# A change to a kernel

A Trainium2 kernel in Tile. Each change is traced through the code before it is run; then its result is given, and at the end why.

## The inputs

From the reference program:

~~~python
D_MODEL = 2048
BATCH = 1
SEQ = 256
DEPTH = 2
HEAD_DIM = 128
MIX_WIDTH = D_MODEL
ATTN_HEADS = (MIX_WIDTH // 2) // HEAD_DIM
ATTN_WIDTH = ATTN_HEADS * HEAD_DIM
GMLP_WIDTH = MIX_WIDTH - ATTN_WIDTH
GMLP_GROUPS = 8
GMLP_GROUP_DIM = GMLP_WIDTH // GMLP_GROUPS
CHUNK = 128
DILATED_BRANCHES = ((128, 1), (512, 4), (2048, 16))
ROPE_THETA = 10000.0
D_FF = 4 * D_MODEL
NORM_EPS = 1e-6
LN_EPS = 1e-5
IN_WIDTH = 3 * ATTN_WIDTH + 2 * GMLP_WIDTH
kernel_name = "hybrid_dilated_attn_gmlp_trunk"
_drawn_inputs = setup_inputs
def setup_inputs(seed: int = 0) -> dict:
    key = jax.random.key(seed)
    ks = jax.random.split(key, 13)
    f32 = jnp.float32
    nrm = lambda k, shape, s: jax.random.normal(k, shape, f32) * s
    return {
        "x": nrm(ks[0], (BATCH, SEQ, D_MODEL), 1.0),
        "norm1_g": 1.0 + nrm(ks[1], (DEPTH, D_MODEL), 0.02),
        "w_in": nrm(ks[2], (DEPTH, D_MODEL, IN_WIDTH), D_MODEL ** -0.5),
        "gmlp_ln_g": 1.0 + nrm(ks[3], (DEPTH, GMLP_GROUPS, GMLP_GROUP_DIM), 0.02),
        "gmlp_ln_b": nrm(ks[4], (DEPTH, GMLP_GROUPS, GMLP_GROUP_DIM), 0.02),
        "w_spatial": nrm(ks[5], (DEPTH, GMLP_GROUPS, CHUNK, CHUNK), CHUNK ** -0.5),
        "b_spatial": 1.0 + nrm(ks[6], (DEPTH, GMLP_GROUPS, CHUNK), 0.1),
        "w_out": nrm(ks[7], (DEPTH, MIX_WIDTH, D_MODEL), MIX_WIDTH ** -0.5),
        "norm2_g": 1.0 + nrm(ks[8], (DEPTH, D_MODEL), 0.02),
        "w_up": nrm(ks[9], (DEPTH, D_MODEL, D_FF), D_MODEL ** -0.5),
        "w_down": nrm(ks[10], (DEPTH, D_FF, D_MODEL), D_FF ** -0.5),
        "final_g": 1.0 + nrm(ks[11], (D_MODEL,), 0.02),
    }
def setup_inputs(seed=0):
    import zlib
    import numpy as np
    out = dict(_drawn_inputs(seed))
    spreads = {}
    factors = {'norm1_g': 3.218, 'gmlp_ln_g': 7.991, 'gmlp_ln_b': 8.0, 'final_g': 8.41, 'norm2_g': 8.0}
    for name, (base, spread) in spreads.items():
        noise = np.random.default_rng([zlib.crc32(name.encode()), seed]).standard_normal(out[name].shape)
        drawn = base * np.exp(spread * noise) if base else spread * noise
        out[name] = __import__('jax').numpy.asarray(drawn.astype(out[name].dtype))
    for name, factor in factors.items():
        out[name] = (out[name] * factor).astype(out[name].dtype)
    return out
~~~

## The kernel

This version passes the check below.

~~~python
import math
from contextlib import ExitStack
import concourse.bass as bass
import concourse.tile as tile
from concourse import mybir
from concourse._compat import with_exitstack
F32 = mybir.dt.float32
F32R = mybir.dt.float32r
I32 = mybir.dt.int32
AF = mybir.ActivationFunctionType
OP = mybir.AluOpType
AX = mybir.AxisListType
P = 128
D = 2048
S = 256
DEPTH = 2
KC = D // P
NH = 8
AW = NH * P
INW = 5 * AW
DFF = 4 * D
NORM_EPS = 1e-6
LN_EPS = 1e-5
SCALE = P ** -0.5
GC0 = math.sqrt(2.0 / math.pi)
GC1 = GC0 * 0.044715
MAGIC = float(0x5F3759DF)
BRANCHES = ((128, 1), (512, 4), (2048, 16))
NEG = -1.0e30
RAW_BUFS = 4
SUB_BUFS = 7
AHEAD = 5
BUDGET = 1.2
def constants():
    import numpy as np
    half = P // 2
    inv = (10000.0 ** (-np.arange(half, dtype=np.float64) / half)).astype(np.float32)
    ang = (np.arange(S, dtype=np.float32)[:, None] * inv[None, :]).astype(np.float64)
    cos, sin = np.cos(ang).T, np.sin(ang).T
    cos = np.concatenate([cos, cos], 0)
    sin = np.concatenate([-sin, sin], 0)
    d = P + np.arange(P)[:, None] - np.arange(2 * P)[None, :]
    n = np.zeros(d.shape)
    for window, dilation in BRANCHES:
        n += (d >= 0) & (d <= window) & (d % dilation == 0)
    mask = np.where(n > 0, np.log(np.maximum(n, 1)), NEG)
    tri = np.triu(np.ones((P, P)))
    return np.concatenate([cos, sin, mask, tri, np.eye(P)], 1).astype(np.float32)
@with_exitstack
def trunk(ctx: ExitStack, tc: tile.TileContext, layout, xT, consts, gains, w, b_sp, w_sp, out):
    nc = tc.nc
    ctx.enter_context(tc.manual_schedule())
    cp = ctx.enter_context(tc.tile_pool(name="cp", bufs=1))
    wp = ctx.enter_context(tc.tile_pool(name="wp", bufs=1))
    tp = ctx.enter_context(tc.tile_pool(name="tp", bufs=1))
    pacc = ctx.enter_context(tc.tile_pool(name="pacc", bufs=2, space=bass.MemoryType.PSUM))
    paux = ctx.enter_context(tc.tile_pool(name="paux", bufs=4, space=bass.MemoryType.PSUM))
    vec, act, pe = nc.vector, nc.scalar, nc.tensor
    def t32(name, shape, bufs=1, tag=None):
        return tp.tile([P, *shape], F32, name=name, tag=tag or name, bufs=bufs)
    def acc_banks():
        return pacc.tile([P, 2, 512], F32, name="acc", tag="acc")
    def aux_bank():
        return paux.tile([P, 512], F32, name="aux", tag="aux")
    class Sub:
        def __init__(self, *spec):
            self.i = len(layout)
            self.kc, self.n = spec[-2:]
            layout.append(spec)
        def load(self, parts):
            self.raw = wp.tile([P, 1024], F32, name="raw", tag="raw", bufs=RAW_BUFS)
            m = 1024 // parts
            for j in range(parts):
                nc.sync.dma_start(self.raw[:, j * m:(j + 1) * m], w[self.i][:, j * m:(j + 1) * m])
        def split(self, parts):
            hi = wp.tile([P, 1024], F32R, name="hi", tag="hi", bufs=SUB_BUFS)
            lo = wp.tile([P, 1024], F32R, name="lo", tag="lo", bufs=SUB_BUFS)
            m = 1024 // parts
            for j in range(parts):
                r = slice(j * m, (j + 1) * m)
                act.activation(hi[:, r], self.raw[:, r], AF.Copy)
                vec.tensor_tensor(lo[:, r], self.raw[:, r], hi[:, r].bitcast(F32), op=OP.subtract)
            self.hi = hi.rearrange("p (k n) -> p k n", n=self.n)
            self.lo = lo.rearrange("p (k n) -> p k n", n=self.n)
    con = cp.tile([P, 1024], F32, name="con")
    cols = cp.tile([P, (2 * DEPTH + 1) * KC + 2 * DEPTH * NH], F32, name="cols")
    g_all = cols[:, 0:(2 * DEPTH + 1) * KC].rearrange("p (a b) -> p a b", b=KC)
    lnb = cols[:, (2 * DEPTH + 1) * KC:].rearrange("p (a b c) -> p a b c", a=DEPTH, b=2)
    cos, sin = con[:, 0:256], con[:, 256:512]
    mask, tri, ident = con[:, 512:768], con[:, 768:896], con[:, 896:1024]
    ones = cp.tile([P, P], F32, name="ones")
    x = cp.tile([P, KC, S], F32, name="x")
    hs = cp.tile([P, KC, 2, S], F32R, name="hs")
    queue, due = [], []
    now = [0]
    def later(delay, cost, fn):
        queue.append((now[0] + delay, cost, fn))
    def soon(delay, fn):
        due.append((now[0] + delay, fn))
    def run_queue(budget):
        for item in [i for i in due if i[0] <= now[0]]:
            due.remove(item)
            item[1]()
        while queue and queue[0][0] <= now[0] and budget > 0:
            _, cost, fn = queue.pop(0)
            budget -= cost
            fn()
    def run_until(done):
        while not done():
            queue.pop(0)[2]()
    def flush():
        while due:
            due.pop(0)[1]()
        run_until(lambda: not queue)
    class Norm:
        def __init__(self, g):
            self.g = g
            self.acc = []
        def chunks(self, c, n=2):
            for j in range(c, c + n):
                act.activation(hs[:, j, 0, :], x[:, j, :], AF.Copy, scale=g_all[:, self.g, j:j + 1])
                vec.scalar_tensor_tensor(hs[:, j, 1, :], x[:, j, :], g_all[:, self.g, j:j + 1],
                                         hs[:, j, 0, :].bitcast(F32), op0=OP.mult, op1=OP.subtract)
        def square(self, c, alone=False):
            sq = t32("nsq", [2, S], tag="cross", bufs=2) if self.acc else t32("nacc", [2, S])
            act.activation(sq, x[:, c:c + 2, :], AF.Square)
            if not self.acc or alone:
                self.acc.append(sq)
            else:
                vec.tensor_tensor(self.acc[0], self.acc[0], sq, op=OP.add)
        def factor(self):
            ps = aux_bank()
            for tt in range(2):
                n = 0
                for a in self.acc:
                    for j in range(2):
                        n += 1
                        pe.matmul(ps[:, tt:tt + 1], lhsT=a[:, j, tt * P:(tt + 1) * P], rhs=ones[:, 0:1],
                                  start=(tt == 0 and n == 1), stop=(n == 2 * len(self.acc)), skip_group_check=True)
            self.r = t32("nr", [2])
            rsqrt(vec, self.r, ps[:, 0:2], 1.0 / D, NORM_EPS, [2])
            self.diag = t32("ndiag", [2, P])
            for tt in range(2):
                vec.tensor_scalar(self.diag[:, tt, :], ident, self.r[:, tt:tt + 1], None, op0=OP.mult)
        def spread(self, copy=True):
            self.ps = aux_bank()
            pe.matmul(self.ps[:, 0:S], lhsT=ones, rhs=self.diag.rearrange("p a b -> p (a b)"), start=True, stop=True)
            if not copy:
                return
            self.R = t32("nR", [S])
            act.activation(self.R, self.ps[:, 0:S], AF.Copy)
    def rsqrt(e, y, src, scale, eps, shape):
        tag = "x".join(map(str, shape))
        v = t32("rv", shape, tag=f"rv{tag}")
        t = t32("rt", shape, tag=f"rt{tag}")
        vec.tensor_scalar(v, src, scale, eps, op0=OP.mult, op1=OP.add)
        vec.tensor_scalar(t.bitcast(I32), v.bitcast(I32), 1, None, op0=OP.logical_shift_right)
        e.tensor_scalar(y.bitcast(I32), t.bitcast(I32), -1.0, MAGIC, op0=OP.mult, op1=OP.add)
        for _ in range(3):
            e.tensor_tensor(t, y, y, op=OP.mult)
            e.tensor_tensor(t, t, v, op=OP.mult)
            e.tensor_scalar(t, t, -0.5, 1.5, op0=OP.mult, op1=OP.add)
            e.tensor_tensor(y, y, t, op=OP.mult)
    steps = []
    def transposed(name, l, row0, nk, col0, ncols, moving, after, between=None):
        order = [(c, k) for c in range(0, ncols, 256) for k in range(0, nk, 4)]
        if between:
            h = nk // 8
            order[h:2 * h], order[2 * h:3 * h] = order[2 * h:3 * h], order[h:2 * h]
        accs = {}
        for n, (c, k0) in enumerate(order):
            if between and n == nk // 4:
                mark(between)
            wt = Sub(name, l, row0 + k0 * P, col0 + c, 4, 256)
            def mm(wt=wt, k0=k0, c=c):
                if k0 == 0:
                    accs[c] = acc_banks()
                for cb in range(2):
                    ps = accs[c][:, cb, :]
                    for k in range(4):
                        xs = moving(k0 + k)
                        pe.matmul(ps, lhsT=wt.hi[:, k, cb * P:(cb + 1) * P], rhs=xs.rearrange("p a b -> p (a b)"),
                                  start=(k0 + k == 0), stop=False, skip_group_check=True)
                        pe.matmul(ps[:, S:], lhsT=wt.lo[:, k, cb * P:(cb + 1) * P], rhs=xs[:, 0, :],
                                  start=False, stop=(k0 + k == nk - 1), skip_group_check=True)
            steps.append((wt, mm, (lambda c=c: after(c, accs[c])) if k0 + 4 == nk else None))
    def natural(name, l, col0, ncols, after):
        for c in range(0, ncols, 512):
            acc = [None]
            for k0 in range(0, KC, 2):
                wt = Sub(name, l, k0 * P, col0 + c, 2, 512)
                def mm(wt=wt, k0=k0, acc=acc):
                    if k0 == 0:
                        acc[0] = acc_banks()
                    for k in range(2):
                        for tt in range(2):
                            xh = hs[:, k0 + k, 0, tt * P:(tt + 1) * P]
                            xl = hs[:, k0 + k, 1, tt * P:(tt + 1) * P]
                            hi, lo = wt.hi[:, k, :], wt.lo[:, k, :]
                            ps = acc[0][:, tt, :]
                            pe.matmul(ps, lhsT=xh, rhs=hi, start=(k0 + k == 0), stop=False)
                            pe.matmul(ps, lhsT=xh, rhs=lo, start=False, stop=False)
                            pe.matmul(ps, lhsT=xl, rhs=hi, start=False, stop=(k0 + k == KC - 1))
                steps.append((wt, mm, (lambda c=c, acc=acc: after(c, acc[0])) if k0 + 2 == KC else None))
    def mark(fn):
        steps.append((None, fn, None))
    def from_hs(k):
        return hs[:, k, :, :]
    def from_tiles(tiles, n):
        return lambda k: tiles[k // n][0][:, k % n, :, :]
    def new_half(cell):
        cell[0] = tp.tile([P, NH, 2, S], F32R, name="half", tag="half", bufs=2)
    def gelu(z, u, then):
        act.activation(u, z, AF.Square)
        def inner():
            vec.scalar_tensor_tensor(u, u, GC0 / (4 * GC1), z, op0=OP.add, op1=OP.mult)
            act.activation(u, u, AF.Tanh, scale=8 * GC1)
            soon(1, outer)
        def outer():
            then(u, z)
        soon(1, inner)
    def joined(z, ps, scale=1.0):
        cross = t32("cross", [2, S], bufs=2)
        act.activation(cross, ps[:, :, S:], AF.Copy, scale=scale)
        if scale == 1.0:
            vec.tensor_tensor(z, cross, ps[:, :, 0:S], op=OP.add)
        else:
            vec.scalar_tensor_tensor(z, ps[:, :, 0:S], scale, cross, op0=OP.mult, op1=OP.add)
    def update(norm, c, ps, final, last):
        vec.tensor_tensor(x[:, c:c + 2, :], x[:, c:c + 2, :], ps[:, :, 0:S], op=OP.add)
        vec.tensor_tensor(x[:, c:c + 2, :], x[:, c:c + 2, :], ps[:, :, S:], op=OP.add)
        if final:
            if not last:
                norm.chunks(c)
            norm.square(c, last and c == KC - 2)
    def layer(l, n1, n2, n3, last):
        par = {}
        def start():
            sb = t32("spb", [NH, P])
            nc.scalar.dma_start(sb, bass.AP(tensor=b_sp.tensor, offset=b_sp.offset + l * AW,
                                            ap=[[0, P], [P, NH], [1, P]]))
            ws = tp.tile([P, NH, P], F32, name="wsp", tag="wsp", bufs=1)
            nc.scalar.dma_start(ws, w_sp[l])
            par["spb"], par["wsp"] = sb, ws
            nc.gpsimd.tensor_tensor(ws, ws, tri[:, None, :].to_broadcast([P, NH, P]), op=OP.mult)
            par["vt"] = t32("vt", [2, AW])
            par["heads"] = par["normed"] = 0
        def shift():
            for i in range(2):
                ps = aux_bank()
                pe.matmul(ps, lhsT=ones, rhs=par["wsp"][:, 4 * i:4 * i + 4, :].rearrange("p a b -> p (a b)"),
                          start=True, stop=True)
                for g in range(4 * i, 4 * i + 4):
                    sb = par["spb"][:, g, :]
                    vec.scalar_tensor_tensor(sb, ps[:, (g - 4 * i) * P:(g - 4 * i + 1) * P], lnb[:, l, 1, g:g + 1], sb,
                                             op0=OP.mult, op1=OP.add)
        mark(start)
        mix_a, mix_g = [None], [None]
        qk = {}
        def after_v(c, ps):
            for tt in range(2):
                act.activation(par["vt"][:, tt, c:c + 512], ps[:, tt, :], AF.Copy, scale=n1.r[:, tt:tt + 1])
        def rope():
            n1.spread()
            n1.cos, n1.sin = t32("cosR", [S]), t32("sinR", [S])
            vec.tensor_tensor(n1.cos, cos, n1.ps[:, 0:S], op=OP.mult)
            vec.tensor_tensor(n1.sin, sin, n1.ps[:, 0:S], op=OP.mult)
            n1.half = t32("nhalf", [2])
            vec.tensor_scalar(n1.half, n1.r, 0.5, None, op0=OP.mult)
        def after_qk(name, j, ps):
            o = t32(name, [2, S], bufs=2)
            joined(o, ps)
            sw = t32("sw", [2, S], bufs=1, tag="tmpA")
            h = P // 2
            act.activation(sw[0:h], o[h:P], AF.Copy)
            act.activation(sw[h:P], o[0:h], AF.Copy)
            vec.tensor_tensor(o, o, n1.cos[:, None, :].to_broadcast([P, 2, S]), op=OP.mult)
            vec.tensor_tensor(sw, sw, n1.sin[:, None, :].to_broadcast([P, 2, S]), op=OP.mult)
            vec.tensor_tensor(o, o, sw, op=OP.add)
            qk[name] = o
            if name == "q":
                q, k = qk["q"], qk["k"]
                later(2, 3.0, lambda: scores(j, q, k))
        def scores(j, q, k):
            s1, s0 = aux_bank(), aux_bank()
            for h in range(2):
                pe.matmul(s1[:, h * S:(h + 1) * S], lhsT=q[:, h, P:S], rhs=k[:, h, :], start=(h == 0), stop=True,
                          skip_group_check=True)
            for h in range(2):
                pe.matmul(s0[:, h * P:(h + 1) * P], lhsT=q[:, h, 0:P], rhs=k[:, h, 0:P], start=(h == 0), stop=True,
                          skip_group_check=True)
            p1, p0 = t32("p1", [2, S], bufs=1), t32("p0", [2, P], bufs=1)
            m = t32("mx", [2, 2])
            den = t32("den", [2, 2])
            for n, (s, p, w) in enumerate(((s1, p1, S), (s0, p0, P))):
                vec.scalar_tensor_tensor(p, s[:, 0:2 * w].rearrange("p (a b) -> p a b", a=2), SCALE,
                                         mask[:, None, 2 * P - w:].to_broadcast([P, 2, w]), op0=OP.mult, op1=OP.add)
                vec.tensor_reduce(m[:, n, :], p, axis=AX.X, op=OP.max, negate=True)
                for h in range(2):
                    act.activation(p[:, h, :], p[:, h, :], AF.Exp, bias=m[:, n, h:h + 1],
                                   accum_out=den[:, n, h:h + 1])
            later(1, 1.5, lambda: normalise(j, p1, p0, den))
        def normalise(j, p1, p0, den):
            vec.reciprocal(den, den)
            for n, p in enumerate((p1, p0)):
                for h in range(2):
                    act.activation(p[:, h, :], p[:, h, :], AF.Copy, scale=den[:, n, h:h + 1])
            later(1, 0.5, lambda: turn(j, p1, p0))
        def turn(j, p1, p0):
            pts = []
            for h in range(2):
                ps = aux_bank()
                for n, src in enumerate((p0[:, h, :], p1[:, h, 0:P], p1[:, h, P:S])):
                    pe.transpose(ps[:, n * P:(n + 1) * P], src, ident)
                pt = t32("pt", [3 * P], bufs=2)
                act.activation(pt, ps[:, 0:3 * P], AF.Copy)
                pts.append(pt)
            later(1, 1.0, lambda: values(j, pts))
        def values(j, pts):
            ps = aux_bank()
            vt = par["vt"]
            for h in range(2):
                c = (2 * j + h) * P
                pe.matmul(ps[:, h * S:(h + 1) * S], lhsT=vt[:, 0, c:c + P], rhs=pts[h][:, 0:S], start=(h == 0),
                          stop=False, skip_group_check=True)
                pe.matmul(ps[:, h * S + P:(h + 1) * S], lhsT=vt[:, 1, c:c + P], rhs=pts[h][:, S:3 * P], start=False,
                          stop=True, skip_group_check=True)
            if mix_a[0] is None:
                new_half(mix_a)
            to_half(mix_a[0], 2 * j, ps.rearrange("p (a b) -> p a b", a=2))
            par["heads"] += 1
        def to_half(t, c, src):
            act.activation(t[:, c:c + 2, 0, :], src, AF.Copy)
            vec.tensor_tensor(t[:, c:c + 2, 1, :], src, t[:, c:c + 2, 0, :].bitcast(F32), op=OP.subtract)
        def after_gv(c, ps):
            z, u = t32("gz", [2, 512], tag="tmpB"), t32("gu", [2, 512], tag="tmpA")
            for tt in range(2):
                act.activation(z[:, tt, :], ps[:, tt, :], AF.Copy, scale=n1.half[:, tt:tt + 1])
            def then(u, z):
                run_until(lambda: par["heads"] == 4)
                if c == 0:
                    par["y"] = t32("gy", [2, AW], tag="vt")
                    par["mv"] = t32("mv", [2, NH, 2])
                vec.scalar_tensor_tensor(par["y"][:, :, c:c + 512], u, 1.0, z, op0=OP.add, op1=OP.mult)
                later(1, 1.5, lambda: stats(c // P))
            gelu(z, u, then)
        def stats(g0):
            y, mv = par["y"], par["mv"]
            st = t32("bst", [2, 4, 6])
            for tt in range(2):
                for g in range(4):
                    vec.bn_stats(st[:, tt, g, :], y[:, tt, (g0 + g) * P:(g0 + g + 1) * P])
            for tt in range(2):
                for g in range(4):
                    vec.bn_aggr(mv[:, tt, g0 + g, :], st[:, tt, g, :])
            later(0, 1.0, lambda: layer_norm(g0))
        def layer_norm(g0):
            y, mv = par["y"], par["mv"]
            r = t32("lr", [2, 4])
            rsqrt(nc.gpsimd, r, mv[:, :, g0:g0 + 4, 1], 1.0, LN_EPS, [2, 4])
            for g in range(4):
                for tt in range(2):
                    yg = y[:, tt, (g0 + g) * P:(g0 + g + 1) * P]
                    nc.gpsimd.tensor_scalar(yg, yg, mv[:, tt, g0 + g, 0:1], r[:, tt, g:g + 1],
                                            op0=OP.subtract, op1=OP.mult)
            par["normed"] += 4
        def spatial(g0):
            run_until(lambda: par["normed"] > g0)
            ps = aux_bank()
            for h in range(2):
                for c in range(2):
                    pe.matmul(ps[:, (2 * h + c) * P:(2 * h + c + 1) * P],
                              lhsT=par["y"][:, c, (g0 + h) * P:(g0 + h + 1) * P],
                              rhs=par["wsp"][:, g0 + h, :], start=(h == 0 and c == 0), stop=True, skip_group_check=True)
            return ps
        def after_gu(c, ps):
            z, u = t32("uz", [2, S], tag="tmpB"), t32("ug", [2, S], tag="tmpA")
            joined(z, ps, 0.5)
            vec.tensor_tensor(z, z, n1.R[:, None, :].to_broadcast([P, 2, S]), op=OP.mult)
            def then(u, z):
                ps = spatial(c // P)
                vec.scalar_tensor_tensor(u, u, 1.0, z, op0=OP.add, op1=OP.mult)
                soon(1, lambda: gate(c // P, u, ps))
            gelu(z, u, then)
        def gate(g0, u, ps):
            sp = t32("sp", [2, S], tag="cross", bufs=2)
            for h in range(2):
                g = g0 + h
                vec.scalar_tensor_tensor(sp[:, h, :].rearrange("p (a b) -> p a b", a=2),
                                         ps[:, h * S:(h + 1) * S].rearrange("p (a b) -> p a b", a=2),
                                         lnb[:, l, 0, g:g + 1],
                                         par["spb"][:, g, None, :].to_broadcast([P, 2, P]),
                                         op0=OP.mult, op1=OP.add)
            vec.tensor_tensor(u, u, sp, op=OP.mult)
            if mix_g[0] is None:
                new_half(mix_g)
            to_half(mix_g[0], g0, u)
        base = len(steps)
        natural("w_in", l, 2 * AW, AW, after_v)
        if l == 0:
            for i in range(KC // 4):
                hook(base + 2 + i, lambda i=i: (n1.square(4 * i), n1.square(4 * i + 2)))
        hook(base + 6, n1.factor)
        hook(base + 8, rope)
        hook(base + 10, shift)
        for j in range(4):
            transposed("w_in", l, 0, KC, AW + j * 256, 256, from_hs, lambda c, ps, j=j: after_qk("k", j, ps))
            transposed("w_in", l, 0, KC, j * 256, 256, from_hs, lambda c, ps, j=j: after_qk("q", j, ps))
        natural("w_in", l, 4 * AW, AW, after_gv)
        transposed("w_in", l, 0, KC, 3 * AW, AW, from_hs, after_gu)
        both = from_tiles([mix_a, mix_g], NH)
        transposed("w_out", l, 0, KC, 0, D, both, lambda c, ps: update(n2, c // P, ps, True, False), between=flush)
        hid = [[None] for _ in range(8)]
        def after_up(e):
            def f(c, ps):
                if hid[e][0] is None:
                    new_half(hid[e])
                z = t32("mz", [2, S], tag="tmpA")
                joined(z, ps)
                vec.tensor_tensor(z, z, n2.R[:, None, :].to_broadcast([P, 2, S]), op=OP.mult)
                vec.scalar_tensor_tensor(z, z, 0.0, z, op0=OP.max, op1=OP.mult)
                to_half(hid[e][0], c // P, z)
            return f
        base = len(steps)
        for e in range(9):
            if e < 8:
                transposed("w_up", l, 0, KC, e * 1024, 1024, from_hs, after_up(e))
            if e:
                transposed("w_down", l, (e - 1) * 1024, 8, 0, D, from_tiles([hid[e - 1]], NH),
                           lambda c, ps, e=e: update(n3, c // P, ps, e == 8, last))
        hook(base + 1, n2.factor)
        hook(base + 2, n2.spread)
    hooks = {}
    def hook(i, fn):
        hooks.setdefault(i, []).append(fn)
    norms = [Norm(i) for i in range(2 * DEPTH + 1)]
    for l in range(DEPTH):
        layer(l, norms[2 * l], norms[2 * l + 1], norms[2 * l + 2], l == DEPTH - 1)
    subs = [wt for wt, _, _ in steps if wt is not None]
    loaded, split = [0], [0]
    def load_to(n, parts=1):
        while loaded[0] < min(n, len(subs)):
            subs[loaded[0]].load(parts)
            loaded[0] += 1
    def split_to(n, parts=1):
        while split[0] < min(n, len(subs)):
            subs[split[0]].split(parts)
            split[0] += 1
            load_to(split[0] + RAW_BUFS)
    xv = xT.rearrange("(k p) t -> p k t", p=P)
    def load_x(c, n):
        nc.sync.dma_start(x[:, c:c + n, :], xv[:, c:c + n, :])
    nc.scalar.dma_start(cols, gains)
    load_x(0, 2)
    load_to(1, 2)
    for c in range(2, 8, 2):
        load_x(c, 2)
        load_to(1 + c // 2)
    nc.scalar.dma_start(con, consts)
    vec.memset(ones, 1.0)
    for c in range(0, KC, 2):
        norms[0].chunks(c, 2)
        if c < 4:
            split_to(c // 2 + 1, 2)
        elif c < 10:
            split_to(c // 2 + 1)
        if 2 <= c < 10:
            load_x(c + 6, 2)
    done = 0
    for n, (wt, mm, after) in enumerate(steps):
        now[0] = done
        if wt is None:
            mm()
        else:
            split_to(done + 1 + AHEAD)
            mm()
            done += 1
            if after is not None:
                after()
        for fn in hooks.get(n, []):
            fn()
        run_queue(BUDGET)
    flush()
    n = norms[-1]
    n.factor()
    n.spread(copy=False)
    ov = out.rearrange("(k p) t -> p k t", p=P)
    for c in range(KC):
        vec.scalar_tensor_tensor(x[:, c, :], x[:, c, :], g_all[:, n.g, c:c + 1], n.ps[:, 0:S], op0=OP.mult, op1=OP.mult)
        if c % 2:
            nc.sync.dma_start(ov[:, c - 1:c + 1, :], x[:, c - 1:c + 1, :])
def kernel(x, norm1_g, w_in, gmlp_ln_g, gmlp_ln_b, w_spatial, b_spatial, w_out, norm2_g, w_up, w_down, final_g):
    import numpy as np
    import concourse.bacc as bacc
    from concourse.bass_utils import run_bass_kernel_spmd
    a = {k: np.asarray(v) for k, v in locals().items() if k not in ("np", "bacc", "run_bass_kernel_spmd")}
    gains = np.stack([v for l in range(DEPTH) for v in (a["norm1_g"][l], a["norm2_g"][l])] + [a["final_g"]])
    norm = np.stack([a["gmlp_ln_g"], a["gmlp_ln_b"]], 1)
    arrays = {
        "xT": a["x"][0].T,
        "consts": constants(),
        "gains": np.concatenate([gains.reshape(-1, P).T, norm.reshape(-1, P).T], 1),
        "b_sp": a["b_spatial"],
        "w_sp": a["w_spatial"].transpose(0, 3, 1, 2),
    }
    arrays = {f"in_{k}": np.ascontiguousarray(v) for k, v in arrays.items()}
    nc = bacc.Bacc("TRN2", target_bir_lowering=False, num_devices=1)
    def dram(k, shape, kind="ExternalInput"):
        return nc.dram_tensor(k, shape, F32, kind=kind).ap()
    ap = {k: dram(k, v.shape) for k, v in arrays.items()}
    count = sum(a[k].size for k in ("w_in", "w_out", "w_up", "w_down")) // (P * 1024)
    layout = []
    with tile.TileContext(nc) as tc:
        trunk(tc, layout, ap["in_xT"], ap["in_consts"], ap["in_gains"], dram("in_w", (count, P, 1024)),
              ap["in_b_sp"], ap["in_w_sp"], dram("out", (D, S), "ExternalOutput"))
    w = np.empty((count, P, 1024), np.float32)
    for i, (k, l, r0, c0, kc, n) in enumerate(layout):
        w[i].reshape(P, kc, n)[:] = a[k][l, r0:r0 + kc * P, c0:c0 + n].reshape(kc, P, n).transpose(1, 0, 2)
    arrays["in_w"] = w
    r = run_bass_kernel_spmd(nc, [arrays], core_ids=[0])
    return np.ascontiguousarray(r.results[0]["out"].T)[None]
~~~

## The check

Each version is built for the chip and then run in the instruction-level simulator with its race detector on. The run must end, and the outputs must be finite and agree with the reference within bounds. A version can fail by a data race, a semaphore race, a deadlock, NaN or inf, wrong values, a read of memory that it has not written, or a refusal by the build. The simulator fills memory that was never written with NaN and refuses most reads of bytes that still belong to an earlier tile. Tile gives a tile its slot at its first write; tiles of one tag take their slots in the order in which the code first writes them, while other ready work may be reordered; a deadlock over slots is found when the kernel is built. The race detector takes semaphore waits and drains, with what follows from them, as order. Queue order serves between TensorE's matmuls and transposes, except in the row-tile case below; on another engine it does not order a compute instruction's write after an earlier compute instruction's read, whatever the distance. It also counts as data races, when nothing orders them, two engines on one PSUM bank and 32-partition quadrant, reads included; two matmuls from different row tiles of one tiling mode into one bank and quadrant; and two Pool instructions in which different Q7 cores both read or both write the same 16 partitions, the cores being counted from each operand's start partition. A wait on an engine's compute instruction covers its earlier compute instructions. Most reads of SBUF or PSUM bytes last written under another tensor's name are refused, padding included.

## Change 1, to the kernel above

~~~diff
--- before.py
+++ after.py
@@ -28,8 +28,8 @@
 BRANCHES = ((128, 1), (512, 4), (2048, 16))
 NEG = -1.0e30
 RAW_BUFS = 4
-SUB_BUFS = 7
-AHEAD = 5
+HI_BUFS = 8
+LO_BUFS = 7
 BUDGET = 1.2
 def constants():
     import numpy as np
@@ -72,16 +72,19 @@
             m = 1024 // parts
             for j in range(parts):
                 nc.sync.dma_start(self.raw[:, j * m:(j + 1) * m], w[self.i][:, j * m:(j + 1) * m])
-        def split(self, parts):
-            hi = wp.tile([P, 1024], F32R, name="hi", tag="hi", bufs=SUB_BUFS)
-            lo = wp.tile([P, 1024], F32R, name="lo", tag="lo", bufs=SUB_BUFS)
+        def high(self, parts):
+            self.h = wp.tile([P, 1024], F32R, name="hi", tag="hi", bufs=HI_BUFS)
+            self.hi = self.h.rearrange("p (k n) -> p k n", n=self.n)
+            m = 1024 // parts
+            for j in range(parts):
+                act.activation(self.h[:, j * m:(j + 1) * m], self.raw[:, j * m:(j + 1) * m], AF.Copy)
+        def low(self, parts):
+            lo = wp.tile([P, 1024], F32R, name="lo", tag="lo", bufs=LO_BUFS)
+            self.lo = lo.rearrange("p (k n) -> p k n", n=self.n)
             m = 1024 // parts
             for j in range(parts):
                 r = slice(j * m, (j + 1) * m)
-                act.activation(hi[:, r], self.raw[:, r], AF.Copy)
-                vec.tensor_tensor(lo[:, r], self.raw[:, r], hi[:, r].bitcast(F32), op=OP.subtract)
-            self.hi = hi.rearrange("p (k n) -> p k n", n=self.n)
-            self.lo = lo.rearrange("p (k n) -> p k n", n=self.n)
+                vec.tensor_tensor(lo[:, r], self.raw[:, r], self.h[:, r].bitcast(F32), op=OP.subtract)
     con = cp.tile([P, 1024], F32, name="con")
     cols = cp.tile([P, (2 * DEPTH + 1) * KC + 2 * DEPTH * NH], F32, name="cols")
     g_all = cols[:, 0:(2 * DEPTH + 1) * KC].rearrange("p (a b) -> p a b", b=KC)
@@ -97,10 +100,11 @@
         queue.append((now[0] + delay, cost, fn))
     def soon(delay, fn):
         due.append((now[0] + delay, fn))
-    def run_queue(budget):
+    def run_due():
         for item in [i for i in due if i[0] <= now[0]]:
             due.remove(item)
             item[1]()
+    def run_queue(budget):
         while queue and queue[0][0] <= now[0] and budget > 0:
             _, cost, fn = queue.pop(0)
             budget -= cost
@@ -236,6 +240,8 @@
     def layer(l, n1, n2, n3, last):
         par = {}
         def start():
+            if l == 0:
+                nc.scalar.dma_start(con, consts)
             sb = t32("spb", [NH, P])
             nc.scalar.dma_start(sb, bass.AP(tensor=b_sp.tensor, offset=b_sp.offset + l * AW,
                                             ap=[[0, P], [P, NH], [1, P]]))
@@ -254,10 +260,16 @@
                     sb = par["spb"][:, g, :]
                     vec.scalar_tensor_tensor(sb, ps[:, (g - 4 * i) * P:(g - 4 * i + 1) * P], lnb[:, l, 1, g:g + 1], sb,
                                              op0=OP.mult, op1=OP.add)
-        mark(start)
+        if l:
+            mark(start)
         mix_a, mix_g = [None], [None]
         qk = {}
         def after_v(c, ps):
+            if l == 0 and c == 0:
+                soon(5, lambda: values_in(c, ps))
+            else:
+                values_in(c, ps)
+        def values_in(c, ps):
             for tt in range(2):
                 act.activation(par["vt"][:, tt, c:c + 512], ps[:, tt, :], AF.Copy, scale=n1.r[:, tt:tt + 1])
         def rope():
@@ -268,7 +280,7 @@
             n1.half = t32("nhalf", [2])
             vec.tensor_scalar(n1.half, n1.r, 0.5, None, op0=OP.mult)
         def after_qk(name, j, ps):
-            o = t32(name, [2, S], bufs=2)
+            o = t32(name, [2, S], bufs=2 if name == "k" else 1)
             joined(o, ps)
             sw = t32("sw", [2, S], bufs=1, tag="tmpA")
             h = P // 2
@@ -397,12 +409,15 @@
             to_half(mix_g[0], g0, u)
         base = len(steps)
         natural("w_in", l, 2 * AW, AW, after_v)
+        d = 0
         if l == 0:
+            d = 7
             for i in range(KC // 4):
-                hook(base + 2 + i, lambda i=i: (n1.square(4 * i), n1.square(4 * i + 2)))
-        hook(base + 6, n1.factor)
-        hook(base + 8, rope)
-        hook(base + 10, shift)
+                hook(base + 6 + i, lambda i=i: (n1.square(4 * i), n1.square(4 * i + 2)))
+            hook(base + 4, start)
+        hook(base + d + 3, n1.factor)
+        hook(base + d + 6, rope)
+        hook(base + d + 8, shift)
         for j in range(4):
             transposed("w_in", l, 0, KC, AW + j * 256, 256, from_hs, lambda c, ps, j=j: after_qk("k", j, ps))
             transposed("w_in", l, 0, KC, j * 256, 256, from_hs, lambda c, ps, j=j: after_qk("q", j, ps))
@@ -437,42 +452,44 @@
     for l in range(DEPTH):
         layer(l, norms[2 * l], norms[2 * l + 1], norms[2 * l + 2], l == DEPTH - 1)
     subs = [wt for wt, _, _ in steps if wt is not None]
-    loaded, split = [0], [0]
+    n_load, n_high, n_low = [0], [0], [0]
+    xv = xT.rearrange("(k p) t -> p k t", p=P)
     def load_to(n, parts=1):
-        while loaded[0] < min(n, len(subs)):
-            subs[loaded[0]].load(parts)
-            loaded[0] += 1
-    def split_to(n, parts=1):
-        while split[0] < min(n, len(subs)):
-            subs[split[0]].split(parts)
-            split[0] += 1
-            load_to(split[0] + RAW_BUFS)
-    xv = xT.rearrange("(k p) t -> p k t", p=P)
-    def load_x(c, n):
-        nc.sync.dma_start(x[:, c:c + n, :], xv[:, c:c + n, :])
+        while n_load[0] < min(n, len(subs)):
+            c = 2 * n_load[0]
+            if c < KC:
+                nc.sync.dma_start(x[:, c:c + 2, :], xv[:, c:c + 2, :])
+            subs[n_load[0]].load(parts)
+            n_load[0] += 1
+    def high_to(n, parts=1):
+        while n_high[0] < min(n, len(subs)):
+            subs[n_high[0]].high(parts)
+            n_high[0] += 1
+    def low_to(n, parts=1):
+        while n_low[0] < min(n, len(subs)):
+            subs[n_low[0]].low(parts)
+            n_low[0] += 1
     nc.scalar.dma_start(cols, gains)
-    load_x(0, 2)
-    load_to(1, 2)
-    for c in range(2, 8, 2):
-        load_x(c, 2)
-        load_to(1 + c // 2)
-    nc.scalar.dma_start(con, consts)
     vec.memset(ones, 1.0)
-    for c in range(0, KC, 2):
-        norms[0].chunks(c, 2)
-        if c < 4:
-            split_to(c // 2 + 1, 2)
-        elif c < 10:
-            split_to(c // 2 + 1)
-        if 2 <= c < 10:
-            load_x(c + 6, 2)
+    for i in range(RAW_BUFS):
+        load_to(i + 1, 2 if i == 0 else 1)
+    for i in range(2):
+        norms[0].chunks(2 * i)
+        high_to(i + 1, 2 - i)
+        low_to(i + 1, 2 - i)
     done = 0
     for n, (wt, mm, after) in enumerate(steps):
         now[0] = done
         if wt is None:
             mm()
         else:
-            split_to(done + 1 + AHEAD)
+            ahead = LO_BUFS - 2 if done > 12 else min(2 + done // 2, LO_BUFS - 2)
+            if done + 2 < KC // 2:
+                norms[0].chunks(2 * done + 4)
+            high_to(done + 2 + ahead)
+            run_due()
+            low_to(done + 1 + ahead)
+            load_to(n_low[0] + RAW_BUFS)
             mm()
             done += 1
             if after is not None:
~~~

### Trace

1. Hunks in order.
   - Constants: `SUB_BUFS`, `AHEAD` go; `HI_BUFS = 8`, `LO_BUFS = 7` arrive (tags `hi`, `lo`).
   - `split` becomes `high` (ACT writes `hi`) and `low` (DVE reads `raw` and `hi`, writes `lo`).
   - `run_due` leaves `run_queue`.
   - `start` for l == 0 now also loads `con`.
   - `mark(start)` stays only for l == 1.
   - `after_v` defers `values_in` for layer 0, c == 0 (an `acc` PSUM tile).
   - Tag `q` falls from 2 slots to 1.
   - Hooks for squares, `start`, `factor`, `rope` and `shift` move.
   - Loads pair an x chunk with a weight sub; the prologue shrinks.
   - The main loop runs `chunks`, `high_to`, `run_due`, `low_to`, `load_to`, then `mm`.

2. Leftover names. `SUB_BUFS`, `AHEAD`, `split_to` and `load_x` have no use left in the new text. `flush` still empties `due` itself. `self.h` is set in `high`, and `low(i)` always follows `high(i)`: the prologue does 1/1 and 2/2, and the loop calls `high_to` one further than `low_to`. Taking `.rearrange` on a tile before its first write also occurs with `g_all` on `cols`. Closed.

3. Raw loads by hand. The prologue loads 0..3 and splits 0 and 1.
   - done=0: ahead=2, `high_to(4)` reads raw 3 (loaded), `low_to(3)`, `load_to(7)`. Load 6 takes the slot of raw 2, whose readers high 2 and low 2 are already written.
   - done=1: ahead=2, high 5, low 4, load 8.
   - done=2: ahead=3, high 7 (8 loaded), low 6, load 10.
   - done=3: high 8, low 7, load 11.
   - done=4: ahead=4, high 10 (11 loaded), low 9, load 13.
   - done=6: ahead=5, high 13 (14 loaded), low 12, load 16.
   - Steady d: high index d+6 is covered by the previous `load_to(d+9)`; new load d+9 replaces raw d+5, which `low_to(d+6)` has just read.
   
   At the end `min(n, len(subs))` clamps all three. No raw tile is read before its load, and no load needs a slot whose reader comes later.

4. Can `hi` or `lo` need a slot still held by a matmul not yet written? At steady d, high index d+6 replaces d+6-8 = d-2, and `mm` has been emitted up to d-1. Low index d+5 replaces d+5-7 = d-2. Early jumps: done=4 writes hi 8 and 9 over 0 and 1, and lo 7 and 8 over 0 and 1, with mm 0..3 emitted. done=6 writes hi 12 over 4 and lo 11 over 4, with mm 5 emitted. Each `mm` at d needs lo d, present since `low_to(d+1+ahead)`. No slot cycle.

5. x and `hs`. Load i < 8 brings x[2i:2i+2], so `load_to(8)` at done=1 completes x. The prologue writes chunks 0..3; the loop with `done + 2 < KC // 2` runs for done 0..5 and writes chunks 4,6,8,10,12,14, two each, thus 4..15. x for `chunks(2*done+4)` is load done+2: index 2 at done=0 (4 loaded), 3 at done=1 (7 loaded), 7 at done=5 (loaded). `mm` at step d reads hs 2d and 2d+1, written two steps earlier. The second column pass, steps 8..15, finds all 16 chunks written. `cols` is loaded before the first chunk.

6. `con` and `start`. In layer 0 `base` is 0, so `start` runs after step 4. First readers: `tri` in that same `start`, after the DMA; `ident` in `factor` at hook 10; `cos` and `sin` in `rope` at hook 13; the mask in `scores` later still. `ones` is set by `memset` before anything. `par["vt"]` is first used at done=12, and `par["wsp"]` and `spb` at hook 15. Every reader follows its writer in the code, and Tile makes the waits.

7. The squares at hooks 6..9 cover chunks 0..14 in pairs: i=3 gives 12 and 14. Factor at 10 reads the full `nacc`. Are they complete? 4 hooks × 2 calls × 2 chunks = 16. Yes.

8. Deferred `values_in`. `after_v(0)` runs at now=7, so `soon(5)` is due at 12. `run_due` in iteration 12 emits it, after `n1.factor` at step 10 gave `n1.r`. The PSUM tile is one of two `acc` slots; c=512 takes the other at step 8; the third `acc_banks()` comes in step 16. It is read at 12 and released in time. c=512 runs directly at 15, after `r`. The lambda holds its own `c` and `ps`.

9. Layer 1: `mark(start)` precedes `base`, factor at base+3, rope at base+6, first `after_v` at base+7, shift at base+8. The squares of norms[2] were all appended in the last w_down updates, so factor at +3 has a full sum. `nr` and `ndiag` of norms[1] were last read by its `spread`. The old `cosR`, `spb` and `nhalf` readers were emitted before layer 0's flush. `shift` precedes every `gate`.

10. Moved due items. `inner` and `outer` now run before the mm of steps d+1 and d+2, the gate before that of d+3. A gu group has 4 steps, so the gate reads `tmpA` before the next `after_gu` writes it at d+4. For gv, `then` runs at A+2 and A+10; the first gu `then` is at A+14, so `run_until(normed > g0)` has the queued or finished `stats` and `layer_norm` items and does not pop an empty list. The last gate at d+3 precedes the `flush` mark, which stands after four w_out steps; k >= 8 (`mix_g`) is read only beyond that mark. Marks do not call `run_due`; none is missed, since flush drains `due`.

11. Single `q` slot. `after_qk("q")` at d queues scores for d+2, normalise d+3, turn d+4, values d+5. Costs of 3.0 and 1.5 each end one pass, and nothing older stands in the queue. The next `q` is written at d+8, well after scores(j). `k` keeps two slots, with k(j+1) at d+4. The tag always gets one bufs value per name. Closes.

12. Space, in bytes per partition.
    - cp: 4096 + 448 + 512 + 16384 + 32768 = 54208.
    - wp: (4+8+7)·4096 = 77824.
    - tp, large tags: nacc 2048, cross 4096, ndiag 1024, nR 1024, half 32768, spb 4096, wsp 4096, vt 8192, cosR and sinR 2048, q 2048, k 4096, tmpA and tmpB 8192, p1 2048, p0 1024, pt 3072 = 79872.
    - tp, small tags: nr, rv2, rt2, rv2x4, rt2x4, nhalf, mx, den, lr at 32 each = 288, mv 128, bst 192, together 608.
    
    Sum: 54208 + 77824 + 80480 = 212512. The Trainium skill's SBUF page gives 224 KiB less 16 KiB of DMA scratch: 212992. It fits with 480 to spare. The old layout needed 2048 less (one fewer hi, one more q). PSUM is 2·2 + 4 = 8 banks, unchanged.

13. Operands and races. `high` is the same ACT copy from F32 to F32R, `low` the same DVE subtract through `bitcast(F32)`. GpSimd gets nothing new in PSUM. Same-engine and cross-engine waits come from Tile; the hooks add no raw semaphore. The matmul start flags, one accumulation group per bank, are untouched, and the PE order of k0 within each group stays. The arithmetic of every value is the same.

14. Weighing. No fault was reached. The riskiest new access is the late read of the first value accumulator in `values_in`, closed by `soon(5, ...)` landing at 12 between factor at 10 and the third `acc_banks()` at 16. SBUF is tight, with a few hundred bytes left, which depends on the tag padding assumed. The forecast is a pass, with a build refusal for space as the residual risk.

Verdict before the run: it passes the check (chance of passing: 91 in 100).

### Result

The version passed the check.

## Why change 1 passed

A near version read memory that it had not written, or went out of bounds:

~~~text
RuntimeError: Attempt to read data for sbuf tensor x_75 (id: 9) accessed memory that's uninitialized
~~~

From that version to this one:

~~~diff
--- before.py
+++ after.py
@@ -454,6 +454,10 @@
     subs = [wt for wt, _, _ in steps if wt is not None]
     n_load, n_high, n_low = [0], [0], [0]
+    xv = xT.rearrange("(k p) t -> p k t", p=P)
     def load_to(n, parts=1):
         while n_load[0] < min(n, len(subs)):
+            c = 2 * n_load[0]
+            if c < KC:
+                nc.sync.dma_start(x[:, c:c + 2, :], xv[:, c:c + 2, :])
             subs[n_load[0]].load(parts)
             n_load[0] += 1
@@ -466,12 +470,7 @@
             subs[n_low[0]].low(parts)
             n_low[0] += 1
-    xv = xT.rearrange("(k p) t -> p k t", p=P)
-    def load_x(c):
-        if c < KC:
-            nc.sync.dma_start(x[:, c:c + 2, :], xv[:, c:c + 2, :])
     nc.scalar.dma_start(cols, gains)
     vec.memset(ones, 1.0)
     for i in range(RAW_BUFS):
-        load_x(2 * i)
         load_to(i + 1, 2 if i == 0 else 1)
     for i in range(2):
@@ -491,7 +490,5 @@
             run_due()
             low_to(done + 1 + ahead)
-            if n_load[0] < n_low[0] + RAW_BUFS:
-                load_x(2 * n_load[0])
-                load_to(n_low[0] + RAW_BUFS)
+            load_to(n_low[0] + RAW_BUFS)
             mm()
             done += 1
~~~

The weak place is the supply of x to `norms[0].chunks(2 * done + 4)`. `load_to` issues several subs in one call. The prologue leaves `n_load` at 4, and at done=0 `load_to(n_low[0] + RAW_BUFS)` is `load_to(7)`, issuing loads 4, 5 and 6.

Here the x DMA stands inside the `while`, with `c = 2 * n_load[0]`, so every load below 8 carries its own pair of chunks. Loads 4 to 6 bring chunks 8 to 13. At done=1, load 7 brings 14 and 15. The loop reads chunk 8 first at done=2 and chunk 14 at done=5, each after its DMA in the code.

The near version called `load_x(2 * n_load[0])` once before the multi-step `load_to`. At done=0 it fetched chunks 8 and 9 while the count rose to 7; at done=1 it fetched 14 and 15. Chunks 10 to 13 had no writer, and the first read would be `chunks(10)` at done=3. The message names `x_75` as uninitialized, which fits; the exact instruction is likely, not printed.

The deciding rule comes from the check and the message: a read of never-written SBUF, like those of `x` in `chunks`, is refused. Tile can order a read after a write only if the code issues that write.

On a chip. No chip run of this version is shown, and a pass in the simulator leaves that open.

The trace in hindsight. The forecast was right. Step 5 decided it: it pairs load done+2 with `chunks(2*done+4)` and counts all 16 chunks.

Three side claims are false. Step 6 has `par["wsp"]` first used at hook 15; the GpSimd multiply in `start` reads it at hook 4. Step 9 says "`nr` and `ndiag` of norms[1] were last read by its `spread`"; `spread` reads `diag` only, and `nr` is last read in `factor`. Step 13 says "one accumulation group per bank"; `scores` puts two in each bank, though the change leaves them alone.

The pass settles the doubt about space in step 14: the build accepted the layout. The total of 212512 bytes recounts correctly, and its 32-byte padding was an assumption.

To carry over. When a paired load is moved next to a catch-up loop, count how many items the loop issues per call and check that the partner load runs once per item, especially on the first trips where the look-ahead jumps.
